# A change to a kernel

A Trainium2 kernel in raw Bass. Each change is traced through the code before it is run; then its result is given, and at the end why.

## The inputs

From the reference program:

~~~python
D_MODEL = 1024
BATCH = 1
SEQ = 512
DEPTH = 2
DEC_BATCH = 8
DEC_SEQ = 16
PAST_LEN = 512
CHUNK = 64
Q_BLOCK = 128
MIX_DIM = D_MODEL
D_FF = 2816
FFN_RES = 0.5
EPS = 1e-6
MLA_HEADS = 8
MLA_NOPE = 64
MLA_ROPE = 32
MLA_V = 64
MLA_Q_LORA = 256
MLA_KV_LORA = 128
ROPE_THETA = 10000.0
MLA_SCALE = (MLA_NOPE + MLA_ROPE) ** -0.5
ML_HEADS = 4
ML_DK = 64
ML_DV = 64
ML_CONV = 4
HG_HEADS = 4
HG_DK = 64
HG_DV = 64
SPLIT_SIZES = (MLA_Q_LORA, MLA_KV_LORA, MLA_ROPE,
               2 * ML_HEADS * ML_DK, ML_HEADS * ML_DV, ML_HEADS * ML_DV, ML_HEADS, ML_HEADS,
               HG_HEADS * HG_DK, HG_HEADS * HG_DK, HG_HEADS * HG_DV, HG_HEADS * HG_DV)
IN_DIM = sum(SPLIT_SIZES)
kernel_name = 'hybrid_stream_mla_mlstm_hgrn2_step'
~~~

The reference program's inputs, by name, type and shape:

~~~text
x_prompt: float32 [1, 512, 1024]
x_sample: float32 [8, 16, 1024]
cache_ckv: float32 [2, 8, 512, 128]
cache_kpe: float32 [2, 8, 512, 32]
state_mlstm_c: float32 [2, 8, 4, 64, 64]
state_mlstm_n: float32 [2, 8, 4, 64]
state_mlstm_m: float32 [2, 8, 4]
state_mlstm_conv: float32 [2, 8, 3, 512]
state_hgrn: float32 [2, 8, 4, 64, 64]
ln_gains: float32 [2, 6, 1024]
w_ffn_in: float32 [2, 2, 1024, 5632]
w_ffn_out: float32 [2, 2, 2816, 1024]
w_in: float32 [2, 1024, 2472]
w_out: float32 [2, 1024, 1024]
mla_q_norm: float32 [2, 256]
mla_kv_norm: float32 [2, 128]
mla_w_uq: float32 [2, 256, 768]
mla_w_uk: float32 [2, 128, 8, 64]
mla_w_uv: float32 [2, 128, 8, 64]
ml_conv_w: float32 [2, 4, 512]
ml_conv_b: float32 [2, 512]
ml_gate_bias: float32 [2, 2, 4]
hg_lb_raw: float32 [2, 256]
hg_norm: float32 [2, 64]
~~~

## The kernel

This version passes the check below. Parts that the changes do not touch are left out, as marked.

~~~python
from contextlib import ExitStack
import numpy as np
import concourse.bass as bass
from concourse import mybir
F32 = mybir.dt.float32
F32R = mybir.dt.float32r
U8 = mybir.dt.uint8
ACT = mybir.ActivationFunctionType
ALU = mybir.AluOpType
AX_X = mybir.AxisListType.X
P = 128
LAYERS, D, DFF = 2, 1024, 2816
TP, NSEQ, TS = 512, 8, 16
T = TP + NSEQ * TS
HALF = T // 2
KD = D // P
# ... lines 17 to 31 left out
PART_AT = [sum(PARTS[:p]) + p * DOWN for p in range(len(PARTS))]
# ... lines 33 to 47 left out
    return DEEP - 1 if n == WOUT + OUT_UNITS - 1 else n % 2
LOADED_BY = [buffer_of(n) for n in range(UNITS)]
LOADS = [LOADED_BY.count(b) for b in range(DEEP)]
# ... lines 51 to 57 stand in the diff
PRODUCTS = ((0, True), (2, True), (1, False), (0, False), (1, False), (3, True), (2, False))
LASTP = len(PRODUCTS) - 1
GROUPS = (slice(0, 1), slice(1, 3), slice(3, 5), slice(5, 6), slice(6, 7))
# ... lines 61 to 66 left out
XC_SUM, XC_LO4 = (0, 1, 4, 5), 2 * QUARTERS
SQ_PRE = {0: 0, 1: 20, 2: 40}
SQ_POST = {0: 8, 1: 28, 2: 48}
EVICT_AT = {0: 0, 1: 4, 2: 6}
HALF_AT = {0: 0, 1: 4, 2: 6}
FIRST_LAST = {0: FFN_UNITS - 1, 1: FFN1 - 1, 2: UNITS - 1}
# ... lines 73 to 79 stand in the diff
G_LN, G_Q, G_KV, G_CW, G_CB, G_END = 0, 48, 50, 51, 67, 71
NB_COLS = G_END - G_Q
LEVELS = (64, 32, 16, 8, 4, 2, 1)
NLEV = len(LEVELS) + 1
# ... lines 84 to 118 left out
    def __init__(self, sem, per_layer, credit=0):
        self.sem, self.per_layer, self.credit = sem, per_layer, credit
    def nth(self, l, k):
        return self.sem, l * self.per_layer + (k + 1 + self.credit)
class Step:
    def __init__(self, event, k):
        self.event, self.sem, self.k = event, event.sem, k
    def nth(self, l, k):
        return self.event.nth(l, self.k + k)
class Chain:
    def __init__(self, eng, sem):
        self.eng, self.sem, self.n = eng, sem, 0
# ... lines 131 to 134 left out
def encoder(nc, A, O):
# ... lines 136 to 139 left out
    def sem(name):
        return ctx.enter_context(nc.semaphore(name))
# ... lines 142 to 144 left out
    def event(name, per_layer, credit=0):
        return Event(sem(name), per_layer, credit)
    X = tile(ctx, "x", [P, KD, T])
    Y = tile(ctx, "y", [P, KD, T])
# ... lines 149 to 183 left out
    GB = tile(ctx, "gb", [P, 2, T])
    UB = tile(ctx, "ub", [P, 2, T])
    R = tile(ctx, "r", [P, T])
    IDENT = tile(ctx, "ident", [P, P])
    ONES = tile(ctx, "ones", [P, P])
# ... lines 189 to 195 left out
    PS = ctx.enter_context(nc.psum_tensor("ps", [P, 8, 512], F32))
    SY, SX = UB[:, 0, :], UB[:, 1, :]
# ... lines 198 to 296 left out
    ROPET, SWAP, PAIR, KPT = UB[NOPE:P, 0, :], UB[0:QK, 1, 0:P], UB[NOPE:P, 1, P:P + ROPE], GB
# ... lines 298 to 313 left out
    y45 = Y[:, 4:6, :].rearrange("p c t -> p (c t)")
# ... lines 315 to 319 left out
    BC, KK = HF, Y[:, 6:8, :]
    ZA, ZL, ZE = Y[:, 0:2, :], Y[:, 2:4, :], Y[:, 4:6, :]
    loaded = [sem(f"loaded{b}") for b in range(DEEP)]
    hi_ready = sem("hi_ready")
    lo_ready = sem("lo_ready")
    unit_done = sem("unit_done")
    drained = sem("drained")
    setup_in = sem("setup_in")
# ... lines 328 to 334 stand in the diff
    x_ready = event("x_ready", 3 * NPC)
    xh_ready = event("xh_ready", 3 * NPC + KD)
    xl_ready = event("xl_ready", 3 * NPC + KD)
# ... lines 338 to 343 left out
    n_x = 2 * QUARTERS + 1
# ... lines 345 to 385 left out
        event(n, TILES) for n in ("nb_ps", "mk_ps", "wexp_sb", "wt_sb", "kw_sb"))
# ... lines 387 to 398 left out
        event(n, TILES) for n in ("kdt_sb", "ho_ps", "hsq_sb", "hrs_sb", "hr_sb", "oo_sb"))
    hup_ps, st_sb = event("hup_ps", 1), event("st_sb", PT_ + 1)
    x_in, xt_act, gained = sem("x_in"), sem("xt_act"), sem("gained")
# ... lines 402 to 414 left out
        b = LOADED_BY[n]
        return loaded[b], (l * LOADS[b] + LOADED_BY[:n + 1].count(b) + i) * LOAD_INC
    def gain(l, g):
# ... lines 418 to 424 stand in the diff
        return stage == 2 and l == LAYERS - 1
    def strassen(f, p, q):
        return (f * (len(PARTS) - 1) + p - 1) * HMAX + q
# ... lines 428 to 444 left out
    N1, N2 = slice(0, HALF), slice(HALF, T)
    T123 = [Y[:, 4 + 2 * e:6 + 2 * e, :].rearrange("p c t -> p (c t)")[:, 0:3 * HALF].rearrange("p (n t) -> p n t", n=3)
            for e in range(2)]
    def held(eng):
        eng.sem_inc(passed, 1)
    def blocks_of(tile_, w):
        for h in range(MH):
            yield h, slice(64 * (h % 2), 64 * (h % 2) + 64), h // 2, w * (h % 2)
# ... lines 453 to 463 left out
    def _(sp):
        def load(u, b, pieces, hold=False, behind=2):
            sp.wait_ge(lo_ready, u - behind + 3)
# ... lines 467 to 508 left out
        def mixers(l):
# ... lines 510 to 512 left out
            sp.wait_ge(unit_done, unit(l, PROJ, 0, 9) + 3)
# ... lines 514 to 557 left out
        for dst, src in (
            (PROW[0:96, 0, :], A["ln_gains"].rearrange("l j (c f) -> (l j c) f", f=P)),
            (HROW[:, :], A["hg_norm"].rearrange("l (a v) -> a (l v)", a=1)),
            (ONES[:, :], A["c_ones"]),
# ... lines 562 to 584 left out
    def _(pe):
# ... lines 586 to 595 left out
        def begin(u):
            pe.wait_ge(lo_ready, u + 3)
            pe.wait_ge(drained, u + 1)
        def wide_unit(l, u, j, split_at):
            begin(u)
            for k in range(KD):
                if split_at is not None:
                    pe.wait_ge(*xl_ready.nth(l, split_at + k))
                for part in range(2):
                    mm = halves(j, 4 * j + 2 * part, k, KD, part, XH, XL)
# ... lines 606 to 614 stand in the diff
                    .then_inc(ms_ready.sem, 1)
        def swept_down(l, stage, base, n):
            first = DOWN - SWEPT
            for h in range(2):
                cut = slice(h * HALF, (h + 1) * HALF)
                for i in range(SWEPT):
                    u = unit(l, base, 0, first + i)
                    wh, wl = down_w(first + i, n)
                    if h == 0:
                        pe.wait_ge(lo_ready, u + 3)
# ... lines 625 to 631 left out
                    mm.then_inc(unit_done if h else unit_half.sem, 1)
        def swept_out(l):
            for h in range(2):
                cut = slice(h * HALF, (h + 1) * HALF)
                for j in range(2):
                    if h == 0:
                        begin(unit(l, WOUT, 1, j))
                    for k in range(KD):
                        for part in range(2):
                            col = slice(part * P, (part + 1) * P)
                            mm = three(PS[:, 4 * j + 2 * h + part, 0:HALF], WH[:, j, k, col], WL[:, j, k, col],
                                       XH[:, k, cut], XL[:, k, cut], k == 0, k == KD - 1)
                        if h and j == 0 and k in (2, 3):
                            sum_squares_y(l, 1, 0, k - 2)
                    mm.then_inc(unit_done if h else unit_half.sem, 1)
        def last_down(l, u, n):
            wh, wl = down_w(DOWN - 1, n)
            begin(u)
            for h in range(2):
                cut = slice(h * HALF, (h + 1) * HALF)
# ... lines 652 to 654 left out
                mm.then_inc(unit_done if h else unit_half.sem, 1)
            finish(l, u)
        def finish(l, u):
# ... lines 658 to 661 left out
                mm.then_inc(xio_ps, 1)
            pe.wait_ge(drained, u + 2)
            for t in range(TILES):
                if t >= 2:
# ... lines 666 to 672 stand in the diff
                        for k, squares in enumerate((SY, GB[:, 0, :], GB[:, 1, :])):
                            mm = pe.matmul(PS[:, 2, n:n + 1], squares[:, cut], ONES[:, 0:1], start=k == 0, stop=k == 2)
                    mm.then_inc(ms_ready.sem, 1)
            pe.wait_ge(gained, KD)
            for t in range(TILES):
                if t == 0:
                    pe.wait_ge(drained, u + 3)
                elif t == 1:
                    pe.wait_ge(xt_act, KD // 2 + 2)
# ... lines 682 to 686 left out
        def sum_squares_x(l, pre):
            pe.wait_ge(*pre_added.nth(l, PRE_ADD * pre + PRE_ADD - 1))
            for n in range(4):
                mm = pe.matmul(PS[:, n, HALF:HALF + T // 4], ONES[:, :], SX[:, n * (T // 4):(n + 1) * (T // 4)],
# ... lines 691 to 696 left out
        def first_pair(l, base, pre, behind):
            def piece(j, n):
                c, cut = PIECES[n]
                for part in range(2):
                    col = slice(part * P, (part + 1) * P)
                    for h in range(2):
                        if cut == slice(0, T) or cut.start == h * HALF:
# ... lines 704 to 709 left out
            for n in range(LEAD):
                pe.wait_ge(*xl_ready.nth(l, SPLIT_PRE[pre] + n))
# ... lines 712 to 718 left out
            for n in range(LEAD, NPC):
                pe.wait_ge(*xl_ready.nth(l, SPLIT_PRE[pre] + n))
                mm = piece(0, n)
                if n == NPC - 1:
                    mm.then_inc(unit_done, 1)
                    sum_squares_x(l, pre)
                    piece(1, n - 1)
                if n != NPC - 2:
                    mm = piece(1, n)
            mm.then_inc(unit_done, 1)
        def product_x(s, k):
# ... lines 730 to 732 left out
            c, cut = {0: (k, N1), 3: (QUARTERS + k, N1), 5: (k, N2), 6: (QUARTERS + k, N2)}[s]
            return XH[:, c, cut], XL[:, c, cut]
        def strassen_unit(l, u, j, g):
            pe.wait_ge(drained, u + 1)
            for s, (bank, fresh) in enumerate(PRODUCTS):
# ... lines 738 to 747 left out
                if s == 5:
                    pe.wait_ge(lo_ready, u + 3)
# ... lines 750 to 755 left out
                mm.then_inc(unit_done if s == LASTP else pd_ps.sem, 1)
        def down(l, base, n, h_from, stage=None):
# ... lines 758 to 771 left out
            for i in range(2):
                chunk(i, n - 1).then_inc(unit_done, 1)
            ends = stage is not None and final(l, stage)
            for i in range(2, DOWN if stage is None else DOWN - 1 if ends else DOWN - SWEPT):
# ... lines 776 to 778 left out
                mm.then_inc(unit_done, 1)
# ... lines 780 to 798 left out
        def proj(l):
# ... lines 800 to 804 left out
            for i in range(2):
                for j in range(2):
# ... lines 807 to 821 left out
                    mm.then_inc(unit_done, 1)
# ... lines 823 to 1242 left out
        pe.sem_inc(unit_done, CREDIT)
# ... lines 1244 to 1246 left out
        for c in range(KD):
            if c >= 3:
                pe.wait_ge(xt_act if c % 2 == 0 else xio_sb, (c - 3) // 2 + 1)
            if c == 5:
# ... lines 1251 to 1253 left out
                pe.matmul(PS[:, 6, 256:256 + LAYERS * DK], ONES[0:1, :], HROW[:, :], start=True, stop=True)\
# ... lines 1255 to 1261 left out
        pe.wait_ge(xt_act, KD // 2)
# ... lines 1263 to 1284 left out
    ENDS_P, ENDS_S = slice(P - 1, TP, P), slice(TP + TS - 1, T, TS)
    TB = GB
    @block.scalar
    def _(act):
        chain = Chain(act, act_chain)
        def run(out, in_, func, **kw):
            return nc.scalar.activation(out, in_, func, **kw)
        def logarithms():
            nc.scalar.preload_act_table_set("natural_log_exp_and_others")
        def split_hi(l, base, i, j):
            act.wait_ge(*arrived(l, base + j, i))
            act.wait_ge(unit_done, unit(l, base, i, j) + 1)
            run(WH[:, j % 2, :, :], RAWK[:, j % 2, :, :], ACT.Copy).then_inc(hi_ready, 1)
        def split_first_hi(l, base, j, freed):
            act.wait_ge(*arrived(l, base + j))
            act.wait_ge(*freed)
            run(NH[:, j, :, :], RAWK[:, j, :, :], ACT.Copy).then_inc(hi_ready, 1)
        def split_third_hi(l, base):
            u = unit(l, base, 0, 2)
            act.wait_ge(*arrived(l, base + 2))
            act.wait_ge(unit_done, u - 3 + 3)
            run(WH[:, 0, :, :], RAWK[:, 0, :, :], ACT.Copy).then_inc(hi_ready, 1)
        def split_last_out_hi(l):
            act.wait_ge(*arrived(l, WOUT + 3))
            act.wait_ge(unit_done, unit(l, WOUT, 0, 1) + 3)
            run(WH[:, 1, :, :], WRAW3, ACT.Copy).then_inc(hi_ready, 1)
        def stores_done(l):
            act.wait_ge(ml_stored, (l + 1) * 256)
            act.wait_ge(stored, (l + 1) * (16 * LAYER_STORES))
        def inverse_rms_x(l, pre):
            act.wait_ge(*ms_ready.nth(l, 3 * pre))
# ... lines 1316 to 1323 left out
            run(r, r, ACT.Exp, scale=-0.5).then_inc(r_ready.sem, 1)
        def square_last(l, h, u):
            if h:
# ... lines 1327 to 1333 stand in the diff
            act.wait_ge(*evicted)
            act.wait_ge(*sq_added.nth(l, added(stage, k - 2, h)))
            cut = slice(h * HALF, (h + 1) * HALF)
            run(GB[:, k % 2, cut], Y[:, k, cut], ACT.Square).then_inc(sq_ready.sem, 1)
        def norm_ffn(l, stage, u, to, nl, nb):
            def first_half(k):
                square_half(l, stage, k, 0, y_half.nth(l, EVICT_AT[stage] + k - SWEPT))
            split_first_hi(nl, nb, 0, (unit_done, u - 5 + 3))
# ... lines 1342 to 1344 left out
            split_first_hi(nl, nb, 1, (unit_done, u - 5 + 3))
            first_half(7)
            inverse_rms_y(l, stage, 0)
            high_of_x(*to, (l, stage), 0)
            square_half(l, stage, 4, 1, (drained, u - 3 + 3))
            high_of_x(*to, (l, stage), 1)
            square_half(l, stage, 5, 1, (drained, u - 2 + 3))
            high_of_x(*to, (l, stage), 2)
            square_half(l, stage, 6, 1, (drained, u - 1 + 3))
            high_of_x(*to, (l, stage), 3)
            square_half(l, stage, 7, 1, (drained, u + 3))
            high_of_x(*to, (l, stage), 4)
            inverse_rms_y(l, stage, 1)
            for n in range(HALVED, NPC):
                high_of_x(*to, (l, stage), n)
        def norm_out(l, to, nl, nb):
# ... lines 1361 to 1380 stand in the diff
        def finish(l, u):
            def gain_of_y(c):
                run(YG[:, c, :], Y[:, c, :], ACT.Copy, scale=gain(l, 40 + c)).then_inc(gained, 1)
            def tile_of_x(t):
                act.wait_ge(xio_ps, KD + t + 2)
                run(XIO[:, t, :], PS[:, END_X[t]:END_X[t] + 2, :].rearrange("p b n -> p (b n)"), ACT.Copy)\
                    .then_inc(xt_act, 1)
# ... lines 1388 to 1393 left out
            act.wait_ge(*ms_ready.nth(l, 7))
            chain.link(run(RT, PS[:, 2, 0:TILES], ACT.Ln, scale=1.0 / D))
            run(RT, RT, ACT.Exp, scale=-0.5).then_inc(r_ready.sem, 1)
# ... lines 1397 to 1403 stand in the diff
            run(GB[:, j, :], GB[:, j, :], ACT.Silu).then_inc(silu_ready.sem, 1)
        def high_h(l, j, k, done):
            act.wait_ge(*done)
# ... lines 1407 to 1411 left out
        def group_hi(l, at, q, g, n):
# ... lines 1413 to 1417 left out
            if q == 0:
                act.wait_ge(unit_done, unit(l, at, 0, 0) + FIRST_FREED[n] - 5)
            elif n == G_S4:
                act.wait_ge(unit_done, unit(l, at, 0, q - 1) + 3)
# ... lines 1422 to 1424 left out
        def seed_y(l, stage, f):
# ... lines 1426 to 1428 left out
            run(SY, SY, ACT.Copy, scale=EPS * D / P).then_inc(sq_added.sem, 1)
        def strassen_up(l, f, p, base):
            at, n = base + PART_AT[p], PARTS[p]
            h0 = f * HT + sum(PARTS[:p])
            def gate_2(q):
                act.wait_ge(*gate_ready.nth(l, h0 + q))
                run(GB[:, q % 2, N2], GB[:, q % 2, N2], ACT.Silu).then_inc(silu_ready.sem, 1)
            for q in range(n):
# ... lines 1437 to 1451 left out
                run(GB[:, j, N2], b, ACT.Copy).then_inc(pc_sb.sem, 1)
# ... lines 1453 to 1459 left out
                run(GB[:, j, N1], GB[:, j, N1], ACT.Silu)
# ... lines 1461 to 1469 left out
        def plain_up(l, f, base):
            n, h0 = PARTS[0], f * HT
            for k in range(n):
# ... lines 1473 to 1475 left out
                if k == 3:
                    for i in range(DEEP):
                        split_hi_d(l, base + n, i, n, (unit_done, u + 2 + i // 2))
                silu(l, k % 2, h0 + k, gate_ready.nth(l, h0 + k))
                high_h(l, k % 2, k, (drained, u + 3) if k else h_ready.nth(l, h_at(f)))
                if k:
                    for c in (2 * k - 2, 2 * k - 1)[0:2] if k < 3 else ():
# ... lines 1483 to 1488 stand in the diff
            act.wait_ge(unit_done, unit(l, base, 1, 1) + 3)
            run(XH[:, 0:QUARTERS, N2], T4[:, :, :], ACT.Copy).then_inc(xc_act.sem, 1)
        def down(l, base, n, stage=None, after=None):
            for k in range(DOWN if stage is None else DOWN - 1 if final(l, stage) else DOWN - SWEPT):
                u = unit(l, base, 0, k)
                if k < DOWN - DEEP:
                    split_hi_d(l, base, k + DEEP, n, (unit_done, u + 3))
# ... lines 1496 to 1499 left out
        def ffn(l, f, base):
# ... lines 1501 to 1522 left out
                norm_ffn(l, 0, last, (l, 1), l, PROJ)
            elif l + 1 < LAYERS:
                norm_ffn(l, 2, last, (l + 1, 0), l + 1, FFN0)
# ... lines 1526 to 1534 stand in the diff
                act.wait_ge(*x_ready.nth(residual[0], NPC * residual[1] + n))
            run(XH[:, c, cut], X[:, c, cut], ACT.Copy, scale=gain(l, 16 * pre + c)).then_inc(xh_ready.sem, 1)
            if cut.stop == T:
                square_x(l, c, pre)
        def proj(l):
            for n in range(PROJ_UNITS):
# ... lines 1541 to 1546 left out
                if n == 2:
# ... lines 1548 to 1550 left out
                    run(ZA, ZA, ACT.Ln, bias=ONES[:, 0:1]).then_inc(zl_sb.sem, 1)
                if n == 6:
                    act.wait_ge(*xl_ready.nth(l, SPLIT_PRE[1] + NPC - 1))
                    act.wait_ge(drained, unit(l, PROJ, 0, 5) + 3)
                    act.wait_ge(*rt_ps.nth(l, 0))
                    run(GB[:, :, :], CQ[:, :, :], ACT.Square)
                    run(R[:, :], CKVT[:, :], ACT.Square).then_inc(mla_sq.sem, 1)
# ... lines 1558 to 1560 left out
                if n >= 8:
                    act.wait_ge(*mla_ms.nth(l, n - 8))
                    r = GB[:, n - 8, :]
# ... lines 1564 to 1571 left out
                if n == 4:
                    act.wait_ge(*zd_sb.nth(l, 0))
                    chain.link(run(ZE, ZE, ACT.Exp, scale=-1.0))
                    run(ZE, ZE, ACT.Ln, bias=ONES[:, 0:1]).then_inc(ze_sb.sem, 1)
        def mla(l):
# ... lines 1577 to 1606 left out
            def pair_output(pair):
                act.wait_ge(*ot_ps.nth(l, pair))
                run(Y[:, pair, 0:TP], PS[:, 2, :], ACT.Copy).then_inc(o_sb.sem, 1)
            def gates_in():
                act.wait_ge(stored, l * (16 * LAYER_STORES) + 16 * 4)
                run(R[0:MH, :], MISC[32:32 + MH, :], ACT.Identity, bias=GBIAS[32:36, l:l + 1])
                run(GB[0:MH, 0, :], MISC[0:MH, :], ACT.Identity, bias=GBIAS[0:4, l:l + 1]).then_inc(ga_sb.sem, 1)
            def gates_log():
                act.wait_ge(*gab_sb.nth(l, 0))
                chain.link(run(GB[0:MH, 1, :], GB[0:MH, 1, :], ACT.Exp, scale=-1.0))
                run(GB[0:MH, 1, :], GB[0:MH, 1, :], ACT.Ln, bias=ONES[0:MH, 0:1]).then_inc(gl_sb.sem, 1)
# ... lines 1618 to 1650 left out
            run(Y[0:24, 3, 0:512], PS[0:24, 1, :], ACT.Copy).then_inc(cn_sb.sem, 1)
# ... lines 1652 to 1739 left out
            run(Y[:, 0:4, TP:T], PS[:, 3, :].rearrange("p (c t) -> p c t", t=P), ACT.Copy).then_inc(mla_done.sem, 1)
# ... lines 1741 to 1744 left out
        def recurrent(l):
# ... lines 1746 to 1757 left out
            def inverse_rms(t):
                act.wait_ge(*ho_ps.nth(l, t))
                run(OSQ[:, :, :].rearrange("p h v -> p (h v)"), HOUT, ACT.Square).then_inc(hsq_sb.sem, 1)
# ... lines 1761 to 1763 left out
            def outputs(t):
                act.wait_ge(*ot2_ps.nth(l, t))
                run(Y[:, 4:8, t * P:(t + 1) * P], PS[:, 7, :].rearrange("p (c t) -> p c t", t=P),
# ... lines 1767 to 1796 left out
        def high_of_y(l, c):
            run(XH[:, c, :], Y[:, c, :], ACT.Copy).then_inc(xh_ready.sem, 1)
        def wout(l):
# ... lines 1800 to 1803 left out
            for n in range(2):
                split_hi(l, WOUT, 0, n + 1)
                if n:
# ... lines 1807 to 1813 stand in the diff
        def x_in_place(c):
            act.wait_ge(xio_ps, c + (1 if c < 5 else 2))
            run(X[:, c, :], psf[:, (c % 3) * 1024:(c % 3) * 1024 + T], ACT.Copy).then_inc(xt_act, 1)
        x_in_place(1)
        x_in_place(3)
        split_first_hi(0, FFN0, 0, (unit_done, CREDIT))
        x_in_place(5)
        act.wait_ge(dve_setup, 4)
        for n in range(NPC):
            if n == 2:
                x_in_place(7)
            if n == 4:
# ... lines 1826 to 1831 stand in the diff
        act.wait_ge(act_setup, 1)
        run(LB[:, 2:4, :], LB[:, 2:4, :], ACT.Ln, bias=ONES[:, 0:1]).then_inc(act_setup, 1)
        act.wait_ge(dve_setup, 8)
# ... lines 1835 to 1845 left out
    def _(dve):
        chain = Chain(dve, dve_chain)
        V = nc.vector
        def split_lo(l, base, i, j):
            dve.wait_ge(hi_ready, unit(l, base, i, j) + 1)
            j = j % 2
            V.tensor_tensor(WL[:, j, :, :], RAWK[:, j, :, :], WH[:, j, :, :].bitcast(F32), ALU.subtract)\
                .then_inc(lo_ready, 1)
        def split_first_lo(l, base, j):
            dve.wait_ge(hi_ready, unit(l, base, 0, j) + 1)
            V.tensor_tensor(NL[:, j, :, :], RAWK[:, j, :, :], NH[:, j, :, :].bitcast(F32), ALU.subtract)\
                .then_inc(lo_ready, 1)
        def split_last_out_lo(l):
            dve.wait_ge(hi_ready, unit(l, WOUT, 0, 3) + 1)
            V.tensor_tensor(WL[:, 1, :, :], WRAW3, WH[:, 1, :, :].bitcast(F32), ALU.subtract).then_inc(lo_ready, 1)
        def split_lo_d(l, base, k, n):
            dve.wait_ge(hi_ready, unit(l, base, 0, k) + 1)
            hi, lo = down_w(k, n)
            V.tensor_tensor(lo, down_raw(k, n), hi.bitcast(F32), ALU.subtract).then_inc(lo_ready, 1)
        def group_lo(l, at, q, g, n):
# ... lines 1866 to 1870 left out
            V.tensor_tensor(lo, group_raw(n, q % 2), hi.bitcast(F32), ALU.subtract)\
                .then_inc(lo_ready if n == G_A22 else pl_sb.sem, 1)
        def block_sum(l, at, q, g, n):
# ... lines 1874 to 1885 left out
            out, in0, in1, op = {S1: (s1, a21, a22, ALU.add), S3: (a21, a11, a21, ALU.subtract),
                                 S2: (s2, s1, a11, ALU.subtract), S4_: (S4[:, :], a12, s2, ALU.subtract)}[n]
            V.tensor_tensor(out, in0, in1, op).then_inc(ss_sb.sem, 1)
        def gated(l, j, h):
            dve.wait_ge(*silu_ready.nth(l, h))
            V.tensor_tensor(UB[:, j, :], GB[:, j, :], UB[:, j, :], ALU.mult).then_inc(h_ready.sem, 1)
        def strassen_up(l, f, p, base):
            at, n = base + PART_AT[p], PARTS[p]
            h0 = f * HT + sum(PARTS[:p])
            def gate_2(q):
                j, u = q % 2, unit(l, at, 0, q)
                dve.wait_ge(unit_done, u + 3)
                V.tensor_tensor(GB[:, j, N2], PS[:, 4 * j + 2, 0:HALF], GB[:, j, N2], ALU.add).then_inc(drained, 1)
            def gate_2_r(q):
                j, u = q % 2, unit(l, at, 0, q)
                dve.wait_ge(drained, u + 3)
                V.tensor_tensor(GB[:, j, N2], GB[:, j, N2], R[:, N2], ALU.mult).then_inc(gate_ready.sem, 1)
            for q in range(n):
# ... lines 1904 to 1925 left out
                V.tensor_tensor(GB[:, j, N1], a, R[:, N1], ALU.mult).then_inc(pu_sb.sem, 1)
                dve.wait_ge(*pc_sb.nth(l, 3 * g + COPY_U3))
                V.tensor_tensor(UB[:, j, N2], c, UB[:, j, N1], ALU.add).then_inc(pu_sb.sem, 1)
                dve.wait_ge(*pd_ps.nth(l, LASTP * g + 5))
                V.tensor_tensor(UB[:, j, N1], d, UB[:, j, N1], ALU.add).then_inc(pu_sb.sem, 1)
# ... lines 1931 to 1949 left out
        def combined_lo(l, f, c):
            dve.wait_ge(*xc_act.nth(l, f * n_x + QUARTERS + c))
            V.tensor_tensor(TC[:, 1, :, c, :], T123[c % 2], TC[:, 0, :, c, :].bitcast(F32), ALU.subtract)\
                .then_inc(xc_dve.sem, 1)
        def fourth_lo(l, f):
            dve.wait_ge(*xc_act.nth(l, f * n_x + 2 * QUARTERS))
            V.tensor_tensor(XL[:, 0:QUARTERS, N2], T4[:, :, :], XH[:, 0:QUARTERS, N2].bitcast(F32), ALU.subtract)\
                .then_inc(xc_dve.sem, 1)
        def plain_up(l, f, base):
            n, h0 = PARTS[0], f * HT
            for k in range(n):
# ... lines 1961 to 1968 left out
                dve.wait_ge(unit_done, u + 3)
# ... lines 1970 to 1983 left out
                V.tensor_tensor(*up, two(GB[:, j, :]), ALU.mult).then_inc(drained, 1)
# ... lines 1985 to 1989 left out
        def down(l, base, n, add, stage=None, after=None):
            def evicted(k):
                dve.wait_ge(unit_done, unit(l, base, 0, k) + 3)
                y, ps = two(Y[:, k, :]), PS[:, 4 * (k % 2):4 * (k % 2) + 2, 0:HALF]
                ins = V.tensor_tensor(y, ps, y, ALU.add) if add else V.tensor_copy(y, ps)
                ins.then_inc(drained, 1)
            for k in range(DOWN if stage is None else DOWN - 1 if final(l, stage) else DOWN - SWEPT):
# ... lines 1997 to 2001 left out
        def last_half(l, h):
            if h:
                dve.wait_ge(unit_done, unit(l, UNITS - 1, 0, 0) + 3)
            else:
                dve.wait_ge(*unit_half.nth(l, HALF_AT[2]))
            y = Y[:, KD - 1, h * HALF:(h + 1) * HALF]
            V.tensor_tensor(y, PS[:, 4 + h, 0:HALF], y, ALU.add).then_inc(drained if h else y_half.sem, 1)
        def swept_down(l, stage, k, h):
            if h:
                dve.wait_ge(unit_done, unit(l, FIRST_LAST[stage], 0, 0) - (KD - 1 - k) + 3)
            else:
                dve.wait_ge(*unit_half.nth(l, HALF_AT[stage] + k - SWEPT))
            y = Y[:, k, h * HALF:(h + 1) * HALF]
            V.tensor_tensor(y, PS[:, 2 * (k - SWEPT) + h, 0:HALF], y, ALU.add).then_inc(drained if h else y_half.sem, 1)
        def swept_out(l, j, h):
            if h:
                dve.wait_ge(unit_done, unit(l, WOUT, 1, j) + 3)
            else:
                dve.wait_ge(*unit_half.nth(l, HALF_AT[1] + j))
            V.tensor_copy(Y[:, SWEPT + 2 * j:SWEPT + 2 * j + 2, h * HALF:(h + 1) * HALF],
                          PS[:, 4 * j + 2 * h:4 * j + 2 * h + 2, 0:HALF]).then_inc(drained if h else y_half.sem, 1)
        def ffn(l, f, base):
            split_lo(l, base, 0, 2)
            plain_up(l, f, base)
            for p, n in enumerate(PARTS):
# ... lines 2027 to 2029 left out
                if p + 1 < len(PARTS):
                    def first_products(k):
                        to = (l, base + PART_AT[p + 1], 0, strassen(f, p + 1, 0))
                        if k == FIRST_FREED[0]:
                            if p == 0:
                                fourth_lo(l, f)
                            for n_sum in (S1, S3, S2, S4_):
                                block_sum(*to, n_sum)
                        for s, freed in enumerate(FIRST_FREED):
                            if freed == k:
                                group_lo(*to, s)
# ... lines 2041 to 2043 left out
        def lo_of_x(l, pre, n):
            c, cut = PIECES[n]
            dve.wait_ge(*xh_ready.nth(l, SPLIT_PRE[pre] + n))
# ... lines 2047 to 2057 stand in the diff
                dve.wait_ge(*r_ready.nth(l, 3 * stage + (1 if n == 0 else 2)))
            chain.link(V.scalar_tensor_tensor(out=Y[:, c, cut], in0=Y[:, c, cut],
                                              scalar=gain(l, 16 * stage + 8 + c),
                                              in1=R[:, cut], op0=ALU.mult, op1=ALU.mult))
            V.tensor_tensor(X[:, c, cut], X[:, c, cut], Y[:, c, cut], ALU.add).then_inc(x_ready.sem, 1)
        def residual_end(l, stage, to):
            for n in range(HALVED, NPC):
                residual_piece(l, stage, n)
                if n > HALVED:
                    lo_of_x(*to, n - 1)
            lo_of_x(*to, NPC - 1)
        def residual_ffn(l, stage, to, nl, nb):
            split_first_lo(nl, nb, 0)
            for k in range(SWEPT, KD):
                swept_down(l, stage, k, 0)
            split_first_lo(nl, nb, 1)
# ... lines 2074 to 2076 left out
            lo_of_x(*to, 0)
            swept_down(l, stage, 5, 1)
            residual_piece(l, stage, 2)
            lo_of_x(*to, 1)
            swept_down(l, stage, 6, 1)
            residual_piece(l, stage, 3)
            lo_of_x(*to, 2)
            swept_down(l, stage, 7, 1)
            residual_piece(l, stage, 4)
            lo_of_x(*to, 3)
            lo_of_x(*to, 4)
            residual_end(l, stage, to)
# ... lines 2089 to 2106 stand in the diff
        def finish(l):
            last_half(l, 0)
            last_half(l, 1)
            for t in range(0, TILES, 2):
# ... lines 2111 to 2115 left out
            for t in range(TILES):
                dve.wait_ge(xio_ps, KD + TILES + t + 2)
                if t % 2:
                    dve.wait_ge(xt_act, KD // 2 + t // 2 + 1)
                V.scalar_tensor_tensor(out=XIO[:, t, :],
                                       in0=PS[:, END_Y[t]:END_Y[t] + 2, :].rearrange("p b n -> p (b n)"),
                                       scalar=RT[:, t:t + 1], in1=XIO[:, t, :], op0=ALU.mult, op1=ALU.add)\
# ... lines 2123 to 2134 left out
        def hgrn_difference(l):
            dve.wait_ge(*zs_sb.nth(l, 0))
            for g in range(2):
                ins = V.tensor_scalar(ZL[:, g, :], ZL[:, g, :], HB[:, l, 2 + g:3 + g], None, ALU.add)
# ... lines 2139 to 2146 left out
        def hgrn_sums(l):
            dve.wait_ge(*ze_sb.nth(l, 0))
            chain.link(V.tensor_tensor(ZA, ZL, ZE, ALU.add))
            for g in range(2):
                for at in (*range(0, TP, P), *range(TP, T, TS)):
                    w = P if at < TP else TS
                    ins = V.tensor_tensor_scan(HF[:, g, at:at + w], ONES[:, 0:w], ZA[:, g, at:at + w], 0.0,
                                               ALU.mult, ALU.add)
            ins.then_inc(bc_sb.sem, 1)
        def output_gate(l):
            dve.wait_ge(*oexp_sb.nth(l, 0))
            chain.link(V.tensor_scalar(OG[:, :, :], OG[:, :, :], 1.0, None, ALU.add))
            chain.link(V.reciprocal(OG[:, :, :], OG[:, :, :]))
        def rotated_keys(l):
            R_, S_ = slice(NOPE, QK), slice(QK, P)
# ... lines 2162 to 2167 left out
            for h in range(2):
                cut = slice(h * HALF, (h + 1) * HALF)
                ins = V.tensor_tensor(MISC[R_, cut], PS[S_, 3 + 4 * h, 0:HALF], UB[S_, 0, cut], ALU.mult)
            chain.link(ins)
            V.tensor_tensor(KPER[S_, :], KPER[R_, :], MISC[R_, :], ALU.add)
            chain.link(V.tensor_tensor(KPER[R_, :], KPER[R_, :], MISC[R_, :], ALU.add))
            dve.sem_inc(kpe_ready.sem, 1)
        def scaled_latents(l):
# ... lines 2176 to 2180 left out
            V.scalar_tensor_tensor(out=CKVT[:, :], in0=CKVT[:, :], scalar=gain(l, G_KV),
                                   in1=GB[:, 1, :], op0=ALU.mult, op1=ALU.mult).then_inc(cq_ready.sem, 1)
        gate_steps = {8: output_gate, 1: hgrn_abs, 2: hgrn_log_sigmoids, 3: hgrn_difference, 5: hgrn_sums}
        def proj(l):
            for n in range(PROJ_UNITS):
# ... lines 2186 to 2196 left out
                dve.wait_ge(unit_done, unit(l, PROJ, 0, n) + 3)
# ... lines 2198 to 2230 left out
        def mla(l):
# ... lines 2232 to 2248 left out
            def normalise(n):
# ... lines 2250 to 2254 left out
                V.tensor_scalar(Y[:, h // 2, at:at + 64], out, MX[:, n % 4, 3:4], None, ALU.mult).then_inc(on_sb.sem, 1)
# ... lines 2256 to 2424 left out
        def recurrent(l):
# ... lines 2426 to 2501 left out
            V.tensor_tensor(WL[:, 0, :, :], WRAW, WH[:, 0, :, :].bitcast(F32), ALU.subtract).then_inc(lo_ready, 1)
# ... lines 2503 to 2517 left out
        def wout(l):
# ... lines 2519 to 2528 left out
            for n in range(2):
                split_lo(l, WOUT, 0, n + 1)
                dve.wait_ge(unit_done, unit(l, WOUT, 0, n) + 3)
# ... lines 2532 to 2536 left out
        dve.sem_inc(lo_ready, CREDIT)
        dve.sem_inc(drained, CREDIT)
# ... lines 2539 to 2543 left out
        def x_in_place(c):
            dve.wait_ge(xio_ps, c + (1 if c < 5 else 2))
            V.tensor_copy(X[:, c, :], psf[:, (c % 3) * 1024:(c % 3) * 1024 + T]).then_inc(xio_sb, 1)
# ... lines 2547 to 2559 left out
        split_first_lo(0, FFN0, 0)
        dve.wait_ge(dve_setup, 4)
        for n in range(NPC):
            if n == 4:
                split_first_lo(0, FFN0, 1)
# ... lines 2565 to 2574 left out
        V.scalar_tensor_tensor(out=HB[:, 1, 0:4].rearrange("p (a b) -> p a b", b=2), in0=LB[:, 0:2, :], scalar=0.0,
                               in1=LB[:, 2:4, :], op0=ALU.min, op1=ALU.subtract).then_inc(dve_setup, 1)
# ... lines 2577 to 2591 left out
    def _(pool):
# ... lines 2593 to 2603 left out
        def sum_y(l, stage):
            if stage == 1:
                pool.wait_ge(*sq_ready.nth(l, SQ_POST[stage]))
# ... lines 2607 to 2613 stand in the diff
            if final(l, stage):
                for k in range(KD - 2):
                    add(k, slice(0, T), k, SQ_POST[stage] + k)
                return
            for k in range(SWEPT):
# ... lines 2619 to 2625 stand in the diff
        def store(dst, src):
            held(pool)
            pool.dma_start(dst, src).then_inc(stored, 16)
        def mla(l):
            pool.wait_ge(unit_done, unit(l, PROJ, 0, 1) + 3)
# ... lines 2631 to 2655 left out
            pool.wait_ge(unit_done, unit(l, PROJ, 0, 9) + 3)
# ... lines 2657 to 2674 left out
            pool.dma_start(O["p_conv"][l, 0], Y[0:3, 2, 0:512]).then_inc(cn_stored, 16)
            pool.dma_start(O["s_conv"][l].rearrange("b r n -> (b r) n"), Y[0:24, 3, 0:512]).then_inc(cn_stored, 16)
# ... lines 2677 to 2692 left out
            store(O["p_m"][l, 0].rearrange("(h a) -> h a", a=1), GB[0:MH, 0, TP - 1:TP])
            store(O["s_m"][l].rearrange("b (h a) -> h b a", a=1), GB[0:MH, 0, ENDS_S].unsqueeze(2))
# ... lines 2695 to 2762 left out
        pool.sem_inc(hl_ready.sem, CREDIT)
        pool.sem_inc(sq_added.sem, 1)
# ... lines 2765 to 2799 left out
~~~

## The check

Each version is built for the chip and then run in the instruction-level simulator with its race detector on. The run must end, and the outputs must be finite and agree with the reference within bounds. A version can fail by a data race, a semaphore race, a deadlock, NaN or inf, wrong values, a read of memory that it has not written, or a refusal by the build. The simulator fills memory that was never written with NaN and refuses most reads of bytes that still belong to an earlier tile.

## Change 1, to the kernel above

~~~diff
--- before.py
+++ after.py
@@ -51,7 +51,7 @@
 LOAD_INC = 64
 C_CQ, C_CKV, C_KPE, C_QK, C_V, C_O, C_I, C_F = 0, 256, 384, 416, 928, 1184, 1440, 1444
 C_HQ, C_HF, C_HI, C_HG = 1448, 1704, 1960, 2216
-PRE_ADD, POST_ADD = KD - 1, 11
+PRE_ADD, POST_AT = KD - 1, (0, 11, 21, 32)
 SWEPT = KD // 2
 QUARTERS = KD // 2
 BLK = QUARTERS * P
@@ -73,7 +73,7 @@
 HALVED = 5
 PIECES = [(c, slice(h * (T // 2), (h + 1) * (T // 2))) for h in range(2) for c in range(HALVED)] + \
     [(c, slice(0, T)) for c in range(HALVED, KD)]
-NPC = len(PIECES)
+NPC, LATE = len(PIECES), 2
 LEAD = HALVED - 2
 SPLIT_PRE = {0: 0, 1: NPC, 2: 2 * NPC + KD}
 SPLIT_MIX = 2 * NPC
@@ -328,7 +328,7 @@
     xio_ps, xio_sb = sem("xio_ps"), sem("xio_sb")
     unit_half, y_half = event("unit_half", 10), event("y_half", 10)
     sq_ready = event("sq_ready", 60)
-    sq_added = event("sq_added", 3 * POST_ADD, 1)
+    sq_added = event("sq_added", POST_AT[3], 1)
     pre_added = event("pre_added", 3 * PRE_ADD)
     ms_ready = event("ms_ready", 9)
     r_ready = event("r_ready", 9)
@@ -418,7 +418,7 @@
         at = l * G_Q + g if g < G_Q else LAYERS * G_Q + l * NB_COLS + g - G_Q
         return PAR[:, at:at + 1]
     def added(stage, k, h):
-        return POST_ADD * stage + k + 1 + (3 * h if k >= SWEPT else 0)
+        return POST_AT[stage] + k + 1 + (3 * h if k >= SWEPT else 0)
     def squared(stage, k, h):
         return SQ_POST[stage] + k + (SWEPT * h if k >= SWEPT else 0)
     def final(l, stage):
@@ -606,9 +606,13 @@
             mm.then_inc(unit_done, 1)
         def sum_squares_y(l, stage, h, n):
             cut = slice(h * HALF, (h + 1) * HALF)
+            three_terms = stage == 1 and h == 1
             if n == 0:
-                pe.wait_ge(*sq_added.nth(l, added(stage, KD - 2, h)))
+                pe.wait_ge(*sq_added.nth(l, added(stage, KD - 3 if three_terms else KD - 2, h)))
                 pe.matmul(PS[:, h, 0:HALF], ONES[:, :], SY[:, cut], start=True, stop=False)
+                if three_terms:
+                    pe.wait_ge(*sq_ready.nth(l, squared(stage, KD - 2, h)))
+                    pe.matmul(PS[:, h, 0:HALF], ONES[:, :], GB[:, 0, cut], start=False, stop=False)
             else:
                 pe.wait_ge(*sq_ready.nth(l, squared(stage, KD - 1, h)))
                 pe.matmul(PS[:, h, 0:HALF], ONES[:, :], GB[:, 1, cut], start=False, stop=True)\
@@ -666,7 +670,7 @@
                     pe.wait_ge(*((xt_act, KD // 2 + t // 2) if t % 2 else (xio_sb, KD // 2 + t // 2)))
                 turned(END_X[t], t, X)
                 if t == 2:
-                    pe.wait_ge(*sq_added.nth(l, POST_ADD * 2 + KD - 2))
+                    pe.wait_ge(*sq_added.nth(l, POST_AT[2] + KD - 2))
                     pe.wait_ge(*sq_ready.nth(l, SQ_POST[2] + KD))
                     for n in range(TILES):
                         cut = slice(n * P, (n + 1) * P)
@@ -1327,7 +1331,7 @@
                 act.wait_ge(drained, u + 3)
             else:
                 act.wait_ge(*y_half.nth(l, EVICT_AT[2]))
-                act.wait_ge(*sq_added.nth(l, POST_ADD * 2 + KD - 2))
+                act.wait_ge(*sq_added.nth(l, POST_AT[2] + KD - 2))
             cut = slice(h * HALF, (h + 1) * HALF)
             run(GB[:, 1, cut], Y[:, KD - 1, cut], ACT.Square).then_inc(sq_ready.sem, 1)
         def square_half(l, stage, k, h, evicted):
@@ -1361,20 +1365,20 @@
             u = unit(l, WOUT, 1, 1)
             for k in range(SWEPT, KD):
                 square_half(l, 1, k, 0, y_half.nth(l, EVICT_AT[1] + k // 2 - 2))
+            act.wait_ge(lo_ready, u + 3)
+            stores_done(l)
+            split_first_hi(nl, nb, 0, (unit_done, u - 2 + 3))
             inverse_rms_y(l, 1, 0)
             for n in range(2):
                 high_of_x(*to, (l, 1), n)
-            act.wait_ge(lo_ready, u + 3)
-            stores_done(l)
-            split_first_hi(nl, nb, 0, (unit_done, u - 2 + 3))
+            split_first_hi(nl, nb, 1, (unit_done, u - 2 + 3))
             high_of_x(*to, (l, 1), 2)
             for k in (4, 5):
                 square_half(l, 1, k, 1, (drained, u - 1 + 3))
-            split_first_hi(nl, nb, 1, (unit_done, u - 2 + 3))
             high_of_x(*to, (l, 1), 3)
-            high_of_x(*to, (l, 1), 4)
             for k in (6, 7):
                 square_half(l, 1, k, 1, (drained, u + 3))
+            high_of_x(*to, (l, 1), 4)
             inverse_rms_y(l, 1, 1)
             for n in range(HALVED, NPC):
                 high_of_x(*to, (l, 1), n)
@@ -1397,7 +1401,7 @@
             tile_of_x(3)
         def square_y(l, k, u, stage):
             act.wait_ge(drained, u + 3)
-            act.wait_ge(*sq_added.nth(l, POST_ADD * stage + k - 1))
+            act.wait_ge(*sq_added.nth(l, POST_AT[stage] + k - 1))
             run(GB[:, k % 2, :], Y[:, k, :], ACT.Square).then_inc(sq_ready.sem, 1)
         def silu(l, j, h, done):
             act.wait_ge(*done)
@@ -1483,6 +1487,7 @@
                         act.wait_ge(*xc_dve.nth(l, f * n_x + XC_SUM[c]))
                         run(TC[:, 0, :, c, :], T123[c % 2], ACT.Copy).then_inc(xc_act.sem, 1)
         def g_of_x(l, f):
+            act.wait_ge(*pre_added.nth(l, PRE_ADD * 2 * f + QUARTERS - 2))
             for c in range(QUARTERS):
                 run(Y[:, c, :], X[:, c, :], ACT.Copy, scale=gain(l, 32 * f + c)).then_inc(xc_act.sem, 1)
         def fourth_hi(l, f, base):
@@ -1526,9 +1531,7 @@
             else:
                 finish(l, last)
         def square_x(l, c, pre):
-            if c >= 3:
-                act.wait_ge(*pre_added.nth(l, PRE_ADD * pre + c - 3))
-            run(GB[:, c % 2, :] if c else SX, X[:, c, :], ACT.Square).then_inc(sq_ready.sem, 1)
+            run(Y[:, c, :] if c else SX, X[:, c, :], ACT.Square).then_inc(sq_ready.sem, 1)
         def high_of_x(l, pre, residual, n):
             c, cut = PIECES[n]
             if residual is not None:
@@ -1807,7 +1810,7 @@
                     split_last_out_hi(l)
                 act.wait_ge(drained, unit(l, WOUT, 0, n) + 3)
                 for c in range(2):
-                    act.wait_ge(*sq_added.nth(l, POST_ADD + 2 * n + c - 1))
+                    act.wait_ge(*sq_added.nth(l, POST_AT[1] + 2 * n + c - 1))
                     run(GB[:, c, :], Y[:, 2 * n + c, :], ACT.Square).then_inc(sq_ready.sem, 1)
             norm_out(l, (l, 2), l, FFN1)
         logarithms()
@@ -1826,6 +1829,8 @@
                 split_first_hi(0, FFN0, 1, (unit_done, CREDIT))
             if PIECES[n][0] % 2 == 0:
                 act.wait_ge(xio_sb, PIECES[n][0] // 2 + 1)
+            else:
+                act.wait_ge(xt_act, PIECES[n][0] // 2 + 1)
             high_of_x(0, 0, None, n)
         act.wait_ge(dve_setup, 7)
         run(LB[:, 2:4, :], LB[:, 2:4, :], ACT.Exp, scale=-1.0).then_inc(act_setup, 1)
@@ -2047,11 +2052,16 @@
             V.scalar_tensor_tensor(out=XL[:, c, cut], in0=X[:, c, cut], scalar=gain(l, 16 * pre + c),
                                    in1=XH[:, c, cut].bitcast(F32), op0=ALU.mult, op1=ALU.subtract)\
                 .then_inc(xl_ready.sem, 1)
-            if cut.stop == T and c:
-                dve.wait_ge(*sq_ready.nth(l, SQ_PRE[pre] + c))
-                if c >= 2:
-                    dve.wait_ge(*pre_added.nth(l, PRE_ADD * pre + c - 2))
-                V.tensor_tensor(SX, SX, GB[:, c % 2, :], ALU.add).then_inc(pre_added.sem, 1)
+            if cut.stop == T and c > LATE:
+                square_added(l, pre, c - LATE)
+            if n == NPC - 1:
+                for c in range(KD - LATE, KD):
+                    square_added(l, pre, c)
+        def square_added(l, pre, c):
+            dve.wait_ge(*sq_ready.nth(l, SQ_PRE[pre] + c))
+            if c >= 2:
+                dve.wait_ge(*pre_added.nth(l, PRE_ADD * pre + c - 2))
+            V.tensor_tensor(SX, SX, Y[:, c, :], ALU.add).then_inc(pre_added.sem, 1)
         def residual_piece(l, stage, n):
             c, cut = PIECES[n]
             if n in (0, HALVED):
@@ -2089,18 +2099,18 @@
         def residual_out(l, to, nl, nb):
             for j in range(2):
                 swept_out(l, j, 0)
+            split_first_lo(nl, nb, 0)
             residual_piece(l, 1, 0)
             residual_piece(l, 1, 1)
             lo_of_x(*to, 0)
             residual_piece(l, 1, 2)
             lo_of_x(*to, 1)
             swept_out(l, 0, 1)
-            split_first_lo(nl, nb, 0)
+            split_first_lo(nl, nb, 1)
             lo_of_x(*to, 2)
             residual_piece(l, 1, 3)
+            swept_out(l, 1, 1)
             residual_piece(l, 1, 4)
-            swept_out(l, 1, 1)
-            split_first_lo(nl, nb, 1)
             lo_of_x(*to, 3)
             lo_of_x(*to, 4)
             residual_end(l, 1, to)
@@ -2607,7 +2617,7 @@
                 held(pool)
                 G.memset(SY, 0.0).then_inc(sq_added.sem, 1)
             def add(k, cut, done, squares):
-                pool.wait_ge(*sq_added.nth(l, POST_ADD * stage + done))
+                pool.wait_ge(*sq_added.nth(l, POST_AT[stage] + done))
                 pool.wait_ge(*sq_ready.nth(l, squares))
                 held(pool)
                 G.tensor_tensor(SY[:, cut], SY[:, cut], GB[:, k % 2, cut], ALU.add).then_inc(sq_added.sem, 1)
@@ -2619,7 +2629,8 @@
                 add(k, slice(0, T), k, squared(stage, k, 0))
             for h in range(2):
                 for k in range(SWEPT, KD - 1):
-                    add(k, slice(h * HALF, (h + 1) * HALF), k + 3 * h, squared(stage, k, h))
+                    if stage != 1 or h == 0 or k < KD - 2:
+                        add(k, slice(h * HALF, (h + 1) * HALF), k + 3 * h, squared(stage, k, h))
         def load(s, dst, src):
             held(pool)
             pool.dma_start(dst, src).then_inc(s, 16)
~~~

### Trace

1. Hunks in order.
- Constants: `POST_ADD = 11` becomes `POST_AT = (0, 11, 21, 32)`; `LATE = 2` is added.
- `sq_added` has 32 per layer instead of 33; `added` uses the new bases.
- `sum_squares_y`: for stage 1, half 1, three matmuls go into PS bank 1 instead of two, the middle one reading `GB[:, 0, cut]`.
- PE `finish`, `square_last`, `square_y`, `wout`, pool `add`: new bases.
- `norm_out`: both `split_first_hi` move earlier, and `high_of_x` 4 moves behind squares 6 and 7.
- `g_of_x`: a wait on `pre_added` is added.
- `square_x`: writes `Y[:, c, :]` instead of GB and drops its wait.
- ACT start: an `xt_act` wait for odd pieces.
- `lo_of_x`: adds run two chunks late, through `square_added`, reading Y.
- `residual_out`: both `split_first_lo` move earlier; `swept_out(1,1)` goes before residual piece 4.
- `sum_y`: the stage 1, half 1, k=6 add is dropped.

2. Do the `sq_added` counts match? The credit makes the start value 1. Stage 0: one seed, four full adds, 3+3 half adds, 11 in all, reaching 12. Stage 1: memset 13, k=0..3 reach 17, half 0 k=4,5,6 reach 20, half 1 k=4,5 reach 22; that is 10, and 11+10=21. Stage 2 has 11, base 21, so the layer's total is 32. A layer then starts at 32l+1, and `Event(…, POST_AT[3], 1)` agrees. The final stage is shorter, but nothing follows it.

3. Stage 1 waits. Pool, half 1: k=4 has done=7, index 18, value 20, so half 0 is complete; k=5 gives 21. `square_half` k=6, h=1 waits `added(1,4,1)`=19, value 21, so the k=4 add has finished with GB[0, N2]. k=7 waits `added(1,5,1)`=20, value 22, which is reachable. k=4, h=1 waits index 14, value 16, the full k=2 add, the last reader of those N2 columns of GB[0]. PE waits index 20, value 22: SY half 1 is final.

4. The middle matmul. `squared(1,6,1)` = 28+6+4 = 38. The stage's squares are 28..31 full, 32..35 half 0, 36..39 half 1, so 38 is k=6, stored in `GB[:, 6 % 2]` = GB[0]. Terms: SY holds k=0..5, GB[0] k=6, GB[1] k=7; each once. The flags are start True, then False, then the existing stop=True. Operands are fp32 SBUF tiles of 320 columns, within a bank. Does anything overwrite GB[0, N2] before PE reads it? Square 7 goes to GB[1], the following `square_x` calls now use Y, and DVE gates write GB after a `unit_done` from later PE work; matmuls complete in program order, as the Trainium skill's TensorE page states. No overwrite is left.

5. What may run between the first and last term on bank 1? The caller sits in left-out lines of `first_pair`; the diff does not alter them, and the new term is issued directly behind the first, so no new interleaving arises.

6. Squares in Y: is `Y[:, c, :]` dead then? Square c occurs at piece 5+c for c<5, and at pieces 10..12 for c=5..7 (`cut.stop == T`). `high_of_x` has waited `x_ready` for that piece, incremented by the DVE add that reads Y; piece c of half 0 came earlier on DVE with its own `x_ready`. Both halves of Y[c] are therefore consumed. Later residual pieces touch other chunks. Evictions of half 1 into Y[4..7] precede residual piece 5. ACT's own square reads of Y are earlier and have been awaited through `sq_added` and `ms_ready`. Pool reads GB only.

7. First layer, pre 0: no residual. Could setup data share Y? The first Y square is at n=6; at n=2 `x_in_place(7)` waited `xio_ps` 9, after the PE transposes of all eight chunks. Alias declarations are left out; no printed line shows a live setup tile in Y. The new `xt_act` wait: c=1 needs 1, c=3 needs 2; `x_in_place(1)`, (3), (5) are issued before the loop, (7) at n=2 before its use at n=12 (needs 4). It cannot block.

8. `square_added` order. c=3,4,5,6,7 issue adds 1,2,3,4,5; at n=12 adds 6 and 7 follow. Seven adds, `PRE_ADD` = 7, ascending. Add c waits `sq_ready` SQ_PRE+c, value covering squares 0..c, so SX is also written; for c≥2 it waits c-1 completed adds, which orders the SX read-after-write. PE's `sum_squares_x` waits the seventh. DVE operands start in the same partition, so no quadrant problem.

9. Who overwrites the squares? `g_of_x` writes Y[0..3]; its wait is index 14f+2, value three adds of that pre: c=1,2,3 have been read. f=1 gives 14, the base of pre 2. Y[4..7] next holds T123, computed by DVE in `plain_up` behind its `r_ready` wait, which follows PE's `sum_squares_x` and so the seventh add, and ACT's writes were already awaited by those adds. In the mixer phase ZA, ZL, ZE are first filled from projection outputs; the printed drain steps are on DVE after `lo_of_x`. The waits of mixer loads in left-out SP lines cannot be read; printed `unit_done` of PROJ 9 is late.

10. Removed ACT wait in `square_x`: it protected GB reuse by c and c-2. Each c now has its own chunk. SX is written only at c=0, as before.

11. Deadlock over the reordered halves? ACT: squares 4..7 of half 0, hi0, rms, high 0, 1, hi1, high 2, squares 4, 5, high 3, squares 6, 7, high 4. DVE: swept (0,0), (1,0), lo-split 0, res 0, 1, lo 0, res 2, lo 1, swept (0,1), lo-split 1, lo 2, res 3, swept (1,1), res 4, lo 3, lo 4. Split 0 needs hi0, which needs only work behind it: the arrival of its load, `lo_ready` u+3, stores, unit u-2. Res 0 needs rms, after hi0. Split 1 needs hi1, after high 1, which needs res 1: earlier. Swept (0,1) needs PE's half 1 j=0, which waits squares 6 and 7 of half 0: issued before hi0. Squares 6, 7 need swept (1,1), which needs res 3 and lo 2: high 2 is earlier. High 4 needs res 4. No cycle.

12. NL is now written before units u-1 and u finish. Does NL overlap WL? `split_third_hi` frees WH[0] and lets WL[0] be rewritten once the previous phase's last unit ends, while units 0 and 1 still use NL, so NL cannot be WL[0]. NH[1] is already written while WH[1] is being read (`u - 2 + 3`), and `residual_ffn` writes NL before sweeping. NL's own declaration is left out; no printed line puts it over WL[1]. ACT still waits `lo_ready` and `stores_done` before both.

13. XH half 0 writes: high 0 follows rms of half 0, whose PE sum sits after all half-0 matmuls. No read remains.

14. Weighing: counts, data and wait orders agree. The riskiest new access is the square in `Y[:, c, :]`, closed by the `x_ready` wait before it and by `g_of_x`'s wait on `pre_added` behind it. Residual doubt lies in unseen aliases of Y and NL. The forecast is a pass.

Verdict before the run: it passes the check (chance of passing: 83 in 100).

### Result

The version passed the check. It also gave the right result on a Trainium2 chip.

## Why change 1 passed

A near version failed with a semaphore race:

~~~text
SemaphoreRace: PE (I-6373) waits for semaphore $114 sq_added >= 22, which can be met by Pool (I-26193) (incremented it to 21), Pool (I-26197) (incremented it to 22) and also by Pool (I-26193) (incremented it to 21), Pool (I-26198) (incremented it to 23): on hardware the wait may pass after either.
~~~

From that version to this one (the hunks that bear on the fault; 4 others are left out):

~~~diff
--- before.py
+++ after.py
@@ -52,5 +52,5 @@
 C_CQ, C_CKV, C_KPE, C_QK, C_V, C_O, C_I, C_F = 0, 256, 384, 416, 928, 1184, 1440, 1444
 C_HQ, C_HF, C_HI, C_HG = 1448, 1704, 1960, 2216
-PRE_ADD, POST_ADD = KD - 1, 11
+PRE_ADD, POST_AT = KD - 1, (0, 11, 21, 32)
 SWEPT = KD // 2
 QUARTERS = KD // 2
@@ -329,5 +329,5 @@
     unit_half, y_half = event("unit_half", 10), event("y_half", 10)
     sq_ready = event("sq_ready", 60)
-    sq_added = event("sq_added", 3 * POST_ADD, 1)
+    sq_added = event("sq_added", POST_AT[3], 1)
     pre_added = event("pre_added", 3 * PRE_ADD)
     ms_ready = event("ms_ready", 9)
@@ -419,5 +419,5 @@
         return PAR[:, at:at + 1]
     def added(stage, k, h):
-        return POST_ADD * stage + k + 1 + (3 * h if k >= SWEPT else 0)
+        return POST_AT[stage] + k + 1 + (3 * h if k >= SWEPT else 0)
     def squared(stage, k, h):
         return SQ_POST[stage] + k + (SWEPT * h if k >= SWEPT else 0)
@@ -2618,5 +2618,5 @@
                 G.memset(SY, 0.0).then_inc(sq_added.sem, 1)
             def add(k, cut, done, squares):
-                pool.wait_ge(*sq_added.nth(l, POST_ADD * stage + done))
+                pool.wait_ge(*sq_added.nth(l, POST_AT[stage] + done))
                 pool.wait_ge(*sq_ready.nth(l, squares))
                 held(pool)
@@ -2630,7 +2630,5 @@
             for h in range(2):
                 for k in range(SWEPT, KD - 1):
-                    if stage == 1 and h == 1 and k == KD - 2:
-                        pool.sem_inc(sq_added.sem, 1)
-                    else:
+                    if stage != 1 or h == 0 or k < KD - 2:
                         add(k, slice(h * HALF, (h + 1) * HALF), k + 3 * h, squared(stage, k, h))
         def load(s, dst, src):
~~~

The most fragile place is PE's early read of `SY[:, cut]` for stage 1, half 1. It waits index 20 of `sq_added`, value 22 in layer 0, before the matmul with `start=True`. The value must mean that the k=5 add has landed.

In the passing version only that add can bring 22. Its own wait is `POST_AT[stage] + done` = 11 + 8 = 19, value 21, so the k=4 add has completed first. The k=6 step issues nothing on Pool, because of `if stage != 1 or h == 0 or k < KD - 2`. The next increment is the stage 2 seed on ACT, behind square 7 of half 1, which itself waits for value 22.

The near version kept the old numbering of 11 per stage by issuing `pool.sem_inc(sq_added.sem, 1)` in place of the k=6 add. Nothing waits between the k=5 add and that increment. The message shows it: after I-26193 makes 21, either I-26197 (22 in order) or I-26198 (23 in order) can satisfy PE's `>= 22`. I-26197 is likely the k=5 add and I-26198 the bare increment.

The rule is in the Trainium skill's PSUM page: a semaphore operation on the sequencer waits only for dispatch of earlier work, not for its completion. PE could then read SY before k=5 was added. The wrong sum on a chip was not run.

The trace in hindsight. The forecast was right. Steps 2 and 3 decided it: ten increments in stage 1 (12 to 22), the k=5 add waiting 21, and PE waiting 22 on a final SY.

What the steps lack is the question whether any other increment could supply 22. Step 3 holds the needed fact, that square 7 of half 1 waits 22, but does not use it to place ACT's seed behind.

Step 5 (caller of `sum_squares_y` for half 1), step 7 (setup aliases of Y), step 9 (writers of T123, SP loads) and step 12 (placement of NL) rested on left-out lines. The simulator's pass shows no conflict there in its run, and the chip run gave the right result.

To carry over. When an accumulation step is dropped from a counted semaphore chain, renumber the waits, or check that any bare `sem_inc` put in its place is ordered behind the completion of the preceding add or behind each wait that does not count it; then check that each awaited value can be reached by only one set of increments.
